# A change to a kernel

A Trainium2 kernel in Tile. Each change is traced through the code before it is run; then its result is given, and at the end why.

## The inputs

From the reference program:

~~~python
D_MODEL = 1024
BATCH = 1
SEQ = 2048
DEPTH = 1
CHUNK = 64
N_MIXERS = 2
N_RWKV = (DEPTH + N_MIXERS - 1) // N_MIXERS
N_GLA = DEPTH // N_MIXERS
D_FF = 4 * D_MODEL
NORM_EPS = 1e-5
RWKV_HEAD = 64
RWKV_HEADS = D_MODEL // RWKV_HEAD
N_SHIFT_MIX = 6
DECAY_LORA = max(32, int(round(1.8 * D_MODEL ** 0.5 / 32)) * 32)
A_LORA = max(32, int(round(1.8 * D_MODEL ** 0.5 / 32)) * 32)
GATE_LORA = max(32, int(round(0.6 * D_MODEL ** 0.8 / 32)) * 32)
GN_EPS = 1e-5 * RWKV_HEAD
GLA_HEADS = 4
GLA_QK = D_MODEL // 2
GLA_V = D_MODEL
GLA_DK = GLA_QK // GLA_HEADS
GLA_DV = GLA_V // GLA_HEADS
GLA_GATE_LORA = 16
GLA_GATE_NORMALIZER = 16.0
GLA_IN = 2 * GLA_QK + 2 * GLA_V + GLA_GATE_LORA
kernel_name = "rwkv7_gla_interleaved_hybrid"
_drawn_inputs = setup_inputs
def setup_inputs(seed: int = 0) -> dict:
    key = jax.random.key(seed)
    ks = jax.random.split(key, 32)
    f32 = jnp.float32
    def nrm(k, shape, scale):
        return jax.random.normal(k, shape, f32) * scale
    D = D_MODEL
    return {
        "x": nrm(ks[0], (BATCH, SEQ, D), 1.0),
        "norm_mix_g": 1.0 + nrm(ks[1], (DEPTH, D), 0.02),
        "norm_ffn_g": 1.0 + nrm(ks[2], (DEPTH, D), 0.02),
        "mlp_up": nrm(ks[3], (DEPTH, D, D_FF), D ** -0.5),
        "mlp_down": nrm(ks[4], (DEPTH, D_FF, D), D_FF ** -0.5),
        "rwkv_mu": jax.random.uniform(ks[5], (N_RWKV, N_SHIFT_MIX, D), f32),
        "rwkv_w_rkv": nrm(ks[6], (N_RWKV, 3, D, D), D ** -0.5),
        "rwkv_w0": nrm(ks[7], (N_RWKV, D), 1.0),
        "rwkv_w1": nrm(ks[8], (N_RWKV, D, DECAY_LORA), D ** -0.5),
        "rwkv_w2": nrm(ks[9], (N_RWKV, DECAY_LORA, D), 0.1 * DECAY_LORA ** -0.5),
        "rwkv_a0": nrm(ks[10], (N_RWKV, D), 0.1),
        "rwkv_a1": nrm(ks[11], (N_RWKV, D, A_LORA), D ** -0.5),
        "rwkv_a2": nrm(ks[12], (N_RWKV, A_LORA, D), 0.1 * A_LORA ** -0.5),
        "rwkv_g1": nrm(ks[13], (N_RWKV, D, GATE_LORA), D ** -0.5),
        "rwkv_g2": nrm(ks[14], (N_RWKV, GATE_LORA, D), GATE_LORA ** -0.5),
        "rwkv_k_k": 0.85 + nrm(ks[15], (N_RWKV, D), 0.02),
        "rwkv_k_a": 1.0 + nrm(ks[16], (N_RWKV, D), 0.02),
        "rwkv_r_k": nrm(ks[17], (N_RWKV, RWKV_HEADS, RWKV_HEAD), 0.1),
        "rwkv_lnx_w": 1.0 + nrm(ks[18], (N_RWKV, D), 0.02),
        "rwkv_lnx_b": nrm(ks[19], (N_RWKV, D), 0.02),
        "rwkv_w_o": nrm(ks[20], (N_RWKV, D, D), D ** -0.5),
        "gla_w_in": nrm(ks[21], (N_GLA, D, GLA_IN), D ** -0.5),
        "gla_w_gk2": nrm(ks[22], (N_GLA, GLA_GATE_LORA, GLA_QK), GLA_GATE_LORA ** -0.5),
        "gla_b_gk2": nrm(ks[23], (N_GLA, GLA_QK), 0.1),
        "gla_gnorm_g": 1.0 + nrm(ks[24], (N_GLA, GLA_DV), 0.02),
        "gla_w_o": nrm(ks[25], (N_GLA, GLA_V, D), GLA_V ** -0.5),
        "final_g": 1.0 + nrm(ks[26], (D,), 0.02),
    }
def setup_inputs(seed=0):
    import zlib
    import numpy as np
    out = dict(_drawn_inputs(seed))
    spreads = {}
    factors = {'norm_ffn_g': 9.527,
     'rwkv_w1': 8.0,
     'rwkv_w2': 8.0,
     'rwkv_k_k': 200.0,
     'rwkv_k_a': 5.045,
     'rwkv_lnx_w': 43.894,
     'rwkv_lnx_b': 40.767,
     'final_g': 22.292}
    for name, (base, spread) in spreads.items():
        noise = np.random.default_rng([zlib.crc32(name.encode()), seed]).standard_normal(out[name].shape)
        drawn = base * np.exp(spread * noise) if base else spread * noise
        out[name] = __import__('jax').numpy.asarray(drawn.astype(out[name].dtype))
    for name, factor in factors.items():
        out[name] = (out[name] * factor).astype(out[name].dtype)
    return out
~~~

## The kernel

This version passes the check below. Parts that the changes do not touch are left out, as marked.

~~~python
import math
from contextlib import ExitStack, nullcontext
import concourse.bass as bass
import concourse.tile as tile
from concourse import mybir
from concourse.masks import make_identity
from concourse._compat import with_exitstack
F32 = mybir.dt.float32
F32R = mybir.dt.float32r
AF = mybir.ActivationFunctionType
ALU = mybir.AluOpType
AX = mybir.AxisListType
PSUM = bass.MemoryType.PSUM
DRAM = bass.MemoryType.DRAM
P = 128
T = 2048
D = 1024
KT = D // P
FT = 4 * D // P
NH = 16
TB = 512
NB = T // TB
WIN = 128
NWB = TB // WIN
CH = 32
NC = WIN // CH
KAPPA = math.exp(-0.5)
SHIFT = KAPPA * WIN / 2
NORM_EPS = 1e-5
GN_EPS = 1e-5 * 64
(V_G, V_MR, V_MK, V_MV, V_MW, V_MA, V_MG, V_W0, V_A0, V_KK, V_KA, V_RK, V_FFN, V_FIN) = range(14)
@with_exitstack
def trunk(ctx: ExitStack, tc, xt, vecs, lnw, lnb, wr, wk, wv, w1a1, w2, a2,
          g1m, g1t, g2m, g2t, wo, up, down, outT):
    nc = tc.nc
    const = ctx.enter_context(tc.tile_pool(name="const", bufs=1))
    dram = ctx.enter_context(tc.tile_pool(name="dram", bufs=1, space=DRAM))
    ident = const.tile([P, P], F32, tag="ident", name="ident")
    make_identity(nc, ident)
    id4 = const.tile([P, 32], F32, tag="id4", name="id4")
    for q in range(4):
        nc.gpsimd.tensor_copy(id4[32 * q:32 * q + 32], ident[32 * q:32 * q + 32, 32 * q:32 * q + 32])
    vec = const.tile([P, 14, KT], F32, tag="vec", name="vec")
    nc.sync.dma_start(vec, vecs)
    d_ar = [dram.tile([NWB, P, KT, NC, 64], F32, tag=f"d_ar{i}", name=f"d_ar{i}") for i in range(NB)]
    d_bk = [dram.tile([NWB, P, KT, NC, 64], F32, tag=f"d_bk{i}", name=f"d_bk{i}") for i in range(NB)]
    d_ec = [dram.tile([P, KT, NWB], F32, tag=f"d_ec{i}", name=f"d_ec{i}") for i in range(NB)]
    d_v = [dram.tile([TB, 2, 512], F32, tag=f"d_v{i}", name=f"d_v{i}") for i in range(NB)]
    d_bon = [dram.tile([P, NWB, 16], F32, tag=f"d_bon{i}", name=f"d_bon{i}") for i in range(NB)]
    d_g = [dram.tile([TB, 2, 512], F32, tag=f"d_g{i}", name=f"d_g{i}") for i in range(NB)]
    d_hn = [dram.tile([P, KT, TB + 1], F32, tag=f"d_hn{i}", name=f"d_hn{i}") for i in range(NB)]
    class Env:
        def __init__(self, sb, ps, **k):
            self.sb, self.ps = sb, ps
            self.__dict__.update(k)
    def wload(e, src, name, rows=P, cols=512, dup=False, tag="w", pool=None):
        bufs = e.wb if tag == "w" else 2
        raw = e.sb.tile([P, 512], F32, tag="wraw", name=f"{name}_w", bufs=e.wr)
        if dup:
            nc.sync.dma_start(raw[0:rows, 0:cols], src)
            nc.sync.dma_start(raw[rows:2 * rows, 0:cols], src)
            rows = 2 * rows
        else:
            nc.sync.dma_start(raw[0:rows, 0:cols], src)
        hi = (pool or e.sb).tile([P, 512], F32R, tag=tag + "h", name=f"{name}_wh", bufs=bufs)
        lo = (pool or e.sb).tile([P, 512], F32R, tag=tag + "l", name=f"{name}_wl", bufs=bufs)
# ... lines 67 to 71 left out
    def wkept(e, src, key, name, keep):
        t = e.sb.tile([P, 2, 512], F32R, tag="w", name=f"{name}_wt", bufs=e.wb)
        if key in d_w:
            nc.sync.dma_start(t.bitcast(F32), d_w[key])
        else:
            raw = e.sb.tile([P, 512], F32, tag="wraw", name=f"{name}_w", bufs=e.wr)
# ... lines 78 to 82 left out
            if keep:
                d_w[key] = dram.tile([P, 2, 512], F32, tag=f"d_{key}", name=f"d_{key}")
                stores.append((d_w[key], t.bitcast(F32)))
        return t[:, 0, :], t[:, 1, :]
    def mm3(out, lhs, rhs, first, last):
        nc.tensor.matmul(out, lhs[0], rhs[0], start=first, stop=False)
        nc.tensor.matmul(out, lhs[0], rhs[1], start=False, stop=False)
        nc.tensor.matmul(out, lhs[1], rhs[0], start=False, stop=last)
    def split(e, src, name):
        hi = e.sb.tile([P, TB], F32R, tag="sh", name=f"{name}h", bufs=e.xb)
        lo = e.sb.tile([P, TB], F32R, tag="sl", name=f"{name}l", bufs=e.xb)
        nc.scalar.copy(hi, src)
        nc.vector.tensor_tensor(lo, src, hi, ALU.subtract)
        return hi, lo
    ones32 = const.tile([P, 33], F32, tag="ones32", name="ones32")
    nc.vector.memset(ones32[:, 0:32], 1.0)
    nc.vector.memset(ones32[:, 32:33], 1.0 / 32.0)
    def norm_sum(h, name, sb, ps, tag, tb, nb=1, late=False, stag="rb"):
        s = sb.tile([P, TB], F32, tag=stag, name=f"{name}c", bufs=1)
        if late:
            pss = ps.tile([P, TB], F32, tag=tag, name=f"{name}s", bufs=nb)
            for k in range(KT):
                sq = sb.tile([P, TB], F32, tag="t0", name=f"{name}q{k}", bufs=tb)
                nc.scalar.activation(sq, h[k], AF.Square)
                j = k % 4
                nc.tensor.matmul(pss[32 * j:32 * j + 32], ones32[:, 0:32], sq, start=(k < 4), stop=(k >= 4),
                                 skip_group_check=True, tile_position=(0, 32 * j))
            nc.scalar.copy(s, pss)
            return s, ones32[:, 32:33]
        else:
            nc.scalar.activation(s, h[0], AF.Square)
            for k in range(1, KT):
                sq = sb.tile([P, TB], F32, tag="t0", name=f"{name}q{k}", bufs=tb)
# ... lines 116 to 118 left out
    def norm_root(so, name, sb, ps, tag, nb=1):
        s, one = so
        pt = ps.tile([P, NWB], F32, tag=tag, name=f"{name}t", bufs=nb)
        for tt in range(NWB):
            nc.tensor.matmul(pt[:, tt:tt + 1], s[:, tt * P:tt * P + P], one, start=(tt == 0), stop=True, skip_group_check=True)
        rs = sb.tile([P, NWB], F32, tag="rs", name=f"{name}r", bufs=2)
        nc.vector.tensor_scalar(out=rs, in0=pt, scalar1=1.0 / D, scalar2=NORM_EPS, op0=ALU.mult, op1=ALU.add)
        nc.vector.reciprocal(rs, rs)
        nc.scalar.sqrt(rs, rs)
        return rs
    def norm_rows(rs, name, ps, tag, nb=1):
        pb = ps.tile([P, TB], F32, tag=tag, name=f"{name}b", bufs=nb)
        for tt in range(NWB):
            nc.tensor.matmul(pb[:, tt * P:tt * P + P], rs[:, tt:tt + 1].to_broadcast((P, P)), ident,
                             start=(tt == 0), stop=True, skip_group_check=True)
        return pb
    def norm(h, name, sb, ps, tag, tb, nb=1, late=False, stag="rb"):
        return norm_rows(norm_root(norm_sum(h, name, sb, ps, tag, tb, nb, late, stag), name, sb, ps, tag, nb), name, ps, tag, nb)
    ommu = const.tile([P, 6, KT], F32, tag="ommu", name="ommu")
    nc.vector.tensor_scalar(out=ommu, in0=vec[:, V_MR:V_MR + 6, :], scalar1=-1.0, scalar2=1.0, op0=ALU.mult, op1=ALU.add)
    def mixed(e, hk, vmu, name, parts=True):
        res = []
        for k in range(KT):
            h = hk(k)
            if parts:
                x32 = e.sb.tile([P, TB], F32, tag="t0", name=f"{name}_{k}", bufs=e.tb)
            elif e.xw:
                x32 = e.sb.tile([P, TB], F32, tag="x32", name=f"{name}_{k}", bufs=e.xw)
            else:
                if k == 0:
                    xall = e.sb.tile([P, KT, TB + 1], F32, tag="hn", name=f"{name}_all")
                x32 = xall[:, k, 0:TB]
            nc.scalar.activation(x32, h[:, 1:TB + 1], AF.Copy, scale=ommu[:, vmu - V_MR, k:k + 1])
            nc.vector.scalar_tensor_tensor(x32, h[:, 0:TB], vec[:, vmu, k:k + 1], x32, ALU.mult, ALU.add)
            res.append(split(e, x32, f"{name}_{k}") if parts else x32)
        return res
    def wraw(e, src, name, cols=512):
        w = e.sb.tile([P, 512], F32, tag="wraw", name=name, bufs=e.wr)
        nc.sync.dma_start(w[:, 0:cols], src)
        return w
    def reload_hn(e, i, name):
        def hk(k):
            h = e.sb.tile([P, TB + 1], F32, tag="xs", name=f"{name}{i}_{k}", bufs=e.xs)
            nc.sync.dma_start(h, d_hn[i][:, k, :])
            return h
        return hk
    def v_proj(e, i, hk, parts=True):
        xs_ = mixed(e, hk, V_MV, f"xv{i}", parts)
        for par in range(2):
            pv = [e.ps.tile([P, 512], F32, tag="mm", name=f"pv{i}_{par}_{tt}", bufs=e.mm) for tt in range(NWB)]
            for k in range(KT):
                w = (wload if parts else wraw)(e, wv[par, k], f"v{i}_{par}_{k}")
                for tt in range(NWB):
                    c = slice(tt * P, tt * P + P)
                    if parts:
                        mm3(pv[tt], (xs_[k][0][:, c], xs_[k][1][:, c]), w, k == 0, k == KT - 1)
                    else:
                        nc.tensor.matmul(pv[tt], xs_[k][:, c], w, start=(k == 0), stop=(k == KT - 1))
                yield
            for tt in range(NWB):
                vs = e.sb.tile([P, TB + 1], F32, tag="xs" if parts and tt % 2 else "vs", name=f"vs{i}_{par}_{tt}", bufs=2)[:, 0:512]
                nc.scalar.copy(vs, pv[tt])
                nc.gpsimd.dma_start(d_v[i][tt * P:tt * P + P, par, :], vs)
    def g_proj(e, i, hk):
        xs_ = mixed(e, hk, V_MG, f"xg{i}", False)
        pt = e.ps.tile([P, TB], F32, tag="mm", name=f"pt{i}", bufs=e.mm)
        w = wraw(e, g1t, f"g1t{i}", cols=256)
        for k in range(KT):
            j = k % 4
            nc.tensor.matmul(pt[32 * j:32 * j + 32], w[:, k * 32:k * 32 + 32], xs_[k], start=(k < 4), stop=(k >= 4),
                             skip_group_check=True, tile_position=(0, 32 * j))
        ts = e.sb.tile([P, TB], F32, tag="t0", name=f"ts{i}", bufs=e.tb)
        nc.scalar.copy(ts, pt)
        yield
        pg = e.ps.tile([P, TB], F32, tag="mm", name=f"pg{i}", bufs=e.mm)
        for hf in range(2):
            w = wraw(e, g1m[hf], f"g1{i}_{hf}")
            for kk in range(4):
                k = hf * 4 + kk
                nc.tensor.matmul(pg, w[:, kk * P:kk * P + P], xs_[k], start=(k == 0), stop=(k == KT - 1))
        pt = e.ps.tile([P, TB], F32, tag="mm", name=f"pu{i}", bufs=e.mm)
        nc.tensor.matmul(pt[0:32], id4, ts, start=True, stop=True)
        yield
        s32 = e.sb.tile([P, TB], F32, tag="t0", name=f"sg{i}", bufs=e.tb)
        nc.scalar.activation(s32, pg, AF.Sigmoid)
        G = split(e, s32, f"sg{i}")
        t32 = e.sb.tile([P, TB], F32, tag="t0", name=f"st{i}", bufs=e.tb)
        nc.scalar.activation(t32[0:32], pt[0:32], AF.Sigmoid)
        G3 = e.sb.tile([P, TB], F32R, tag="G3", name=f"G3{i}")
        nc.scalar.copy(G3[0:32], t32[0:32])
        nc.vector.tensor_tensor(G3[32:64], t32[0:32], G3[0:32], ALU.subtract)
        nc.scalar.copy(G3[64:96], t32[0:32])
        for par in range(2):
            w = wload(e, g2m[par], f"g2{i}_{par}")
            raw = e.sb.tile([P, 512], F32, tag="wraw", name=f"g2t{i}_{par}", bufs=e.wr)
            for q in range(3):
                nc.sync.dma_start(raw[32 * q:32 * q + 32], g2t[par])
            w3 = e.sb.tile([P, 512], F32R, tag="wh", name=f"g23{i}_{par}", bufs=e.wb)
            nc.scalar.copy(w3[0:96], raw[0:96])
            nc.vector.tensor_tensor(w3[64:96], raw[64:96], w3[64:96], ALU.subtract)
            for tt in range(NWB):
                c = slice(tt * P, tt * P + P)
                pm = e.ps.tile([P, 512], F32, tag="mm", name=f"pm{i}_{par}_{tt}", bufs=e.mm)
                mm3(pm, (G[0][:, c], G[1][:, c]), w, True, False)
                nc.tensor.matmul(pm, G3[0:96, c], w3[0:96], start=False, stop=True)
                gs = e.sb.tile([P, TB + 1], F32, tag="vs", name=f"gs{i}_{par}_{tt}", bufs=2)[:, 0:512]
                nc.scalar.copy(gs, pm)
                nc.gpsimd.dma_start(d_g[i][tt * P:tt * P + P, par, :], gs)
            yield
    pm_, pe_ = ExitStack(), ExitStack()
    am = pm_.enter_context(tc.tile_pool(name="am", bufs=1, side="right"))
    psm = pm_.enter_context(tc.tile_pool(name="psm", bufs=1, space=PSUM, side="right"))
    ae = pe_.enter_context(tc.tile_pool(name="ae", bufs=1))
    pse = pe_.enter_context(tc.tile_pool(name="pse", bufs=1, space=PSUM))
    e = Env(am, psm, wb=3, wr=3, xb=10, tb=3, mm=4, xw=0, xs=2)
    hn = am.tile([P, KT, TB + 1], F32, tag="hn", name="hn")
    nc.gpsimd.memset(hn[:, :, 0:1], 0.0)
    kappa_b = ae.tile([P, 2], F32, tag="kappa_b", name="kappa_b")
    nc.gpsimd.memset(kappa_b[:, 0:1], SHIFT)
    nc.gpsimd.memset(kappa_b[:, 1:2], -SHIFT)
    half = ae.tile([P, 4, KT], F32, tag="half", name="half")
    for n, v in enumerate((V_KK, V_W0, V_A0, V_KA)):
        nc.vector.tensor_scalar_mul(half[:, n, :], vec[:, v, :], 0.5)
    omka = ae.tile([P, KT], F32, tag="omka", name="omka")
    nc.vector.tensor_scalar(out=omka, in0=half[:, 3, :], scalar1=-1.0, scalar2=1.0, op0=ALU.mult, op1=ALU.add)
    ones = ae.tile([P, WIN], F32, tag="ones", name="ones")
    nc.gpsimd.memset(ones, 1.0)
    selk = ae.tile([P, 2, 32], F32, tag="selk", name="selk")
# ... lines 247 to 250 left out
    selb = ae.tile([P, KT, P], F32R, tag="selb", name="selb")
    sel16 = ae.tile([P, 2, KT], F32, tag="sel16", name="sel16")
    selb32 = ae.tile([P, KT, 2, 64], F32, tag="ag", name="selb32")
# ... lines 254 to 263 left out
    cum = ae.tile([P, 4, NWB, WIN + 1], F32, tag="cum", name="cum")
# ... lines 265 to 267 left out
    def head(i):
        t0 = i * TB
        if i > 0:
            nc.vector.tensor_copy(hn[:, :, 0:1], hn[:, :, TB:TB + 1])
        xs = [hn[:, k, 1:TB + 1] for k in range(KT)]
        for k in range(KT):
            nc.sync.dma_start(xs[k], xt[k, :, t0:t0 + TB])
        psB = norm(xs, f"a{i}", am, psm, "mm", e.tb, e.mm, i == 0, "nsum")
        for k in range(KT):
            nc.vector.scalar_tensor_tensor(xs[k], xs[k], vec[:, V_G, k:k + 1], psB, ALU.mult, ALU.mult)
            yield k
        nc.gpsimd.dma_start(d_hn[i], hn)
    def lora(i):
        psL = psm.tile([P, TB], F32, tag="mm", name=f"psL{i}", bufs=e.mm)
        for hf in range(2):
            wl = am.tile([P, 512], F32, tag="wraw", name=f"wl{i}_{hf}", bufs=e.wr)
            nc.sync.dma_start(wl, w1a1[hf])
            wm = am.tile([P, 512], F32, tag="wsm", name=f"wm{i}_{hf}", bufs=1)
            ws = am.tile([P, 4, 2, 64], F32, tag="wsc", name=f"ws{i}_{hf}", bufs=1)
# ... lines 287 to 291 left out
            for kk in range(4):
                k = hf * 4 + kk
                nc.tensor.matmul(psL, wm[:, kk * P:kk * P + P], hn[:, k, 1:TB + 1], start=(k == 0), stop=False)
                nc.tensor.matmul(psL, ws[:, kk].rearrange("p a b -> p (a b)"), hn[:, k, 0:TB], start=False, stop=(k == KT - 1))
        tw = am.tile([P, TB], F32, tag="t0", name=f"tw{i}", bufs=e.tb)
        TW = ae.tile([P, TB], F32R, tag="TW", name=f"TW{i}", bufs=2)
        TA = ae.tile([P, TB], F32R, tag="TA", name=f"TA{i}", bufs=2)
# ... lines 299 to 304 left out
    RB = 8
    KB = 10
    def r_proj(i, then):
        rr = rks[i][0]
        xs_ = mixed(e, hn_of, V_MR, f"xr{i}")
        for m in range(KT):
            if m == AHEAD:
                then()
            pm = psm.tile([P, TB], F32, tag="mm", name=f"pr{i}_{m}", bufs=e.mm)
            for hf in range(2):
                w = wload(e, wr[m, hf], f"r{i}_{m}_{hf}")
                for kk in range(4):
                    k = hf * 4 + kk
                    mm3(pm, (w[0][:, kk * P:kk * P + P], w[1][:, kk * P:kk * P + P]), xs_[k], k == 0, k == KT - 1)
            rr.append(ae.tile([P, TB], F32, tag="rr", name=f"rr{i}_{m}", bufs=RB))
            nc.scalar.copy(rr[m], pm)
            yield
    def headsum(ps_, rows, half_):
        for j in range(4):
            nc.tensor.matmul(ps_[32 * j:32 * j + 32], selk[:, half_, :], rows[4 * half_ + j], start=(half_ == 0), stop=(half_ == 1),
                             skip_group_check=True, tile_position=(0, 32 * j))
    def k_proj(i, start=None):
        kr = []
        psN = pse.tile([P, TB], F32, tag="sumn", name=f"psN{i}", bufs=1)
        rks[i] = [[], kr, psN]
        sqs = []
        xs_ = mixed(e, (lambda k: (next(start), hn[:, k, :])[1]) if start else hn_of, V_MK, f"xk{i}")
        if start:
            run(start)
        for m in range(KT):
            pm = psm.tile([P, TB], F32, tag="mm", name=f"pk{i}_{m}", bufs=e.mm)
# ... lines 336 to 340 left out
            kr.append(ae.tile([P, TB], F32, tag="kr", name=f"kr{i}_{m}", bufs=KB))
            nc.scalar.copy(kr[m], pm)
            sqs.append(ae.tile([P, TB], F32, tag="sq", name=f"sq{i}_{m}", bufs=4))
# ... lines 344 to 347 left out
    def epilogue(i):
        rr, kr, psN = rks[i]
        TW, TA = tws[i]
        nn = ae.tile([P, TB], F32, tag="nn", name=f"nn{i}")
# ... lines 352 to 354 left out
        nh = ae.tile([P, TB], F32R, tag="nh", name=f"nh{i}")
        nl = ae.tile([P, TB], F32R, tag="nl", name=f"nl{i}")
# ... lines 357 to 359 left out
        ec = ae.tile([P, KT, NWB], F32, tag="ec", name=f"ec{i}")
        psO = pse.tile([P, TB], F32, tag="sumo", name=f"psO{i}", bufs=1)
        for hf in range(2):
            w2p = wload(e, w2[hf], f"w2{i}_{hf}", rows=64, dup=True, tag="w2", pool=ae)
            a2p = wload(e, a2[hf], f"a2{i}_{hf}", rows=64, dup=True, tag="w2", pool=ae)
            ag = ae.tile([P, 4, TB], F32, tag="ag", name=f"ag{i}_{hf}")
            for mm in range(4):
                m = hf * 4 + mm
                c = slice(mm * P, mm * P + P)
                pz = pse.tile([P, TB], F32, tag="ez", name=f"pz{i}_{m}", bufs=1)
                nc.tensor.matmul(pz, w2p[0][:, c], TW, start=True, stop=False)
                nc.tensor.matmul(pz, w2p[1][:, c], TW, start=False, stop=True)
                nc.scalar.activation(cum[:, mm, :, 1:WIN + 1], pz.rearrange("p (w t) -> p w t", w=NWB), AF.Tanh,
                                     scale=0.5, bias=half[:, 1, m:m + 1])
# ... lines 374 to 376 left out
                pq = pse.tile([P, TB], F32, tag="ez", name=f"pq{i}_{m}", bufs=1)
                nc.tensor.matmul(pq, a2p[0][:, c], TA, start=True, stop=False)
                nc.tensor.matmul(pq, a2p[1][:, c], TA, start=False, stop=True)
                nc.scalar.activation(ag[:, mm, :], pq, AF.Tanh, scale=0.5, bias=half[:, 2, m:m + 1])
            yield
            for mm in range(4):
                m = hf * 4 + mm
                ex = ae.tile([P, NWB, WIN + 1], F32, tag="ex", name=f"ex{i}_{m}")
                ei = ae.tile([P, NWB, WIN], F32, tag="ei", name=f"ei{i}_{m}")
# ... lines 386 to 388 left out
                pn = pse.tile([P, TB], F32, tag="bc", name=f"pn{i}_{m}")
                nc.tensor.matmul(pn, selb[:, m, :], nh, start=True, stop=False)
                nc.tensor.matmul(pn, selb[:, m, :], nl, start=False, stop=True)
                kkn = ae.tile([P, TB], F32, tag="kkn", name=f"kkn{i}_{m}", bufs=1)
                nc.vector.scalar_tensor_tensor(kkn, kr[m], half[:, 0, m:m + 1], pn, ALU.mult, ALU.mult)
                ar = ae.tile([P, NWB, NC, 64], F32, tag="arbk", name=f"ar{i}_{m}", bufs=3)
                bk = ae.tile([P, NWB, NC, 64], F32, tag="arbk", name=f"bk{i}_{m}", bufs=3)
                def v4(t):
                    return t.rearrange("p (w c t) -> p w c t", w=NWB, c=NC)
# ... lines 398 to 404 left out
                km = ae.tile([P, TB], F32, tag="km", name=f"km{i}_{m}", bufs=2)
# ... lines 406 to 415 left out
        so = ae.tile([P, TB], F32, tag="nn", name=f"so{i}")
        nc.scalar.copy(so, psO)
        pb = pse.tile([P, NWB, 16], F32, tag="bc", name=f"pb{i}")
        for tt in range(NWB):
            nc.tensor.matmul(pb[:, tt, :], so[:, tt * P:tt * P + P], sel16.rearrange("p a m -> p (a m)"),
                             start=(tt == 0), stop=True, skip_group_check=True)
        bon = ae.tile([P, NWB, 16], F32, tag="bon", name=f"bon{i}")
        nc.vector.tensor_copy(bon, pb)
        nc.gpsimd.dma_start(d_bon[i], bon)
        yield
    def run(g):
        for _ in g:
            pass
    def interleave(main, side, pattern):
        n = iter(pattern)
        for _ in main:
            for _ in range(next(n, 0)):
                next(side, None)
    def ahead(i):
        if i < NB:
            run(head(i))
            lora(i)
    AHEAD = 3
    PATR = (1, 1, 1, 1, 1, 1, 0, 0)
    PATK = (0, 1, 1, 1, 1, 1, 1, 0)
    PATV = (1, 1, 1, 1, 1, 1, 1, 1, 1, 1, 1, 1, 0, 0, 0, 0)
    def hn_of(k):
        return hn[:, k, :]
    start = head(0)
    g = k_proj(0, start)
    next(g)
    lora(0)
    run(g)
    run(v_proj(e, 0, hn_of))
    for i in range(NB - 1):
        side = epilogue(i)
        interleave(r_proj(i, lambda: ahead(i + 1)), side, PATR)
        interleave(k_proj(i + 1), side, PATK)
        run(side)
    side = epilogue(NB - 1)
    interleave(r_proj(NB - 1, lambda: None), side, PATR)
    interleave(v_proj(e, NB - 1, hn_of), side, PATV)
    run(side)
    run(g_proj(e, 0, reload_hn(e, 0, "g")))
    pe_.close()
    bq = ctx.enter_context(tc.tile_pool(name="bq", bufs=1))
    psb = ctx.enter_context(tc.tile_pool(name="psb", bufs=1, space=PSUM))
    lnwb = bq.tile([P, D], F32, tag="lnwb", name="lnwb")
    nc.sync.dma_start(lnwb, lnw.to_broadcast((P, D)))
    lnbb = bq.tile([P, D], F32, tag="lnbb", name="lnbb")
    nc.sync.dma_start(lnbb, lnb.to_broadcast((P, D)))
    mask = bq.tile([P, 64], F32, tag="mask", name="mask")
    nc.gpsimd.memset(mask, 1.0)
    for q in range(4):
        r = slice(32 * q, 32 * q + 32)
        nc.gpsimd.affine_select(out=mask[r, 0:32], in_=mask[r, 0:32], compare_op=ALU.is_gt, fill=0.0, base=0,
                                pattern=[[1, 32]], channel_multiplier=-1)
        nc.gpsimd.affine_select(out=mask[r, 32:64], in_=mask[r, 32:64], compare_op=ALU.is_ge, fill=0.0, base=0,
                                pattern=[[1, 32]], channel_multiplier=-1)
    for q in (0, 2):
        nc.gpsimd.memset(mask[32 * q:32 * q + 32, 0:32], 0.0)
    M = bq.tile([P, 32, 32], F32, tag="M", name="M")
    nc.gpsimd.memset(M, 0.0)
    NS = NC + 1
    suv = [[bq.tile([P, 8, 64], F32, tag=f"suv{a}{b}", name=f"suv{a}{b}") for b in range(2)] for a in range(NS)]
    for a in range(NS):
        for b in range(2):
            nc.vector.memset(suv[a][b], 0.0)
    NLS = 2
    ls0 = [bq.tile([P, 8, 64], F32, tag=f"ls0{b}", name=f"ls0{b}") for b in range(2)]
    ls1 = bq.tile([P, 8, 64], F32, tag="ls1", name="ls1")
    ls = [ls0, [ls1, ls1]]
    for b in range(2):
        r = slice(64 * b, 64 * b + 64)
        nc.vector.tensor_copy(ls0[b][r], ident[r, r].unsqueeze(1).to_broadcast((64, 8, 64)))
    xbd = bq.tile([P, 4, NC, P], F32, tag="xbd", name="xbd")
    nc.gpsimd.memset(xbd, 0.0)
    zts = {}
    made = {}
    EARLY = 10
    CB = 1
    HP3 = 0
    SLACK = 4
    SLACK2 = 2
    class Win:
        pass
    def b_pre(w, r, bp, ps, cfg):
        i, wd = divmod(w, NWB)
        Le = bp.tile([P, 8, NC, 64], F32, tag="Le", name=f"Le{w}", bufs=cfg["l"])
        Lo = bp.tile([P, 8, NC, 64], F32, tag="Lo", name=f"Lo{w}", bufs=cfg["l"])
        bk = bp.tile([P, 8, NC, 64], F32, tag="Bk", name=f"Bk{w}", bufs=cfg["l"])
        ec = bp.tile([P, KT], F32, tag="ecw", name=f"ecw{w}", bufs=cfg["l"])
        bon = bp.tile([P, 16], F32, tag="bonw", name=f"bonw{w}", bufs=2)
# ... lines 509 to 513 left out
        sy = bp.tile([P, 8, NC, 32], F32, tag="sys", name=f"sy{w}")
        for c in range(0, NC, 2):
            sct = ps.tile([P, 2, 2, 4, 64], F32, tag="st", name=f"sc{w}_{c}")
            sce, sco = sct[:, 0], sct[:, 1]
            for e2 in range(2):
                for k in range(4):
                    for (sc, L, rw, hf, cl) in ((sce, Le, 0, 0, 64), (sco, Lo, 64, 0, 0), (sce, Le, 0, 1, 0), (sco, Lo, 64, 1, 64)):
                        p, rr = 4 * hf + k, slice(rw, rw + 64)
                        nc.tensor.matmul(sc[cl:cl + 64, e2, k, :], bk[rr, p, c + e2, :], L[rr, p, c + e2, :],
                                         start=(e2 + k == 0), stop=True, skip_group_check=True, tile_position=(rw, cl))
            c2 = slice(c, c + 2)
            for n, sc in enumerate((sce, sco)):
                nc.scalar.copy(sy[0:96, 4 * n:4 * n + 4, c2, :].rearrange("s p c t -> s c p t"), sc[0:96, :, :, 0:32])
            for (sc, L, cl, hf, to) in ((sce, Le, 64, 0, 64), (sce, Le, 0, 1, 64), (sco, Lo, 0, 0, 0), (sco, Lo, 64, 1, 0)):
# ... lines 528 to 532 left out
    def b_solve(w, r, bp):
# ... lines 534 to 537 left out
        tmp = bp.tile([P, 256], F32, tag="tmp", name=f"tmp{w}")
# ... lines 539 to 546 left out
    def b_inv(w, bp):
        iv = bp.tile([P, 8, NC, 32], F32, tag="sys", name=f"iv{w}")
        nc.vector.transpose(iv[0:96].rearrange("s p c t -> s t (p c)"), M[0:96])
        for q in range(4):
            r = slice(32 * q, 32 * q + 32)
            src = slice(64 * (q // 2), 64 * (q // 2) + 32)
            hq = slice(4 * (q % 2), 4 * (q % 2) + 4)
            (nc.vector.tensor_copy if q % 2 else nc.scalar.copy)(xbd[r, :, :, r], iv[src, hq])
    def together(first, producers):
        for p in producers:
            tc.add_manual_dep(first.ins, p.ins.name,
                              mybir.DependencyInfo(mybir.DependencyClass.Sync, mybir.DependencyReason.DATA), reason="run")
    def b_chunk(w, c, r, bp, ps, cfg):
        i, wd = divmod(w, NWB)
        Le, Lo, bk, ec = r.Le, r.Lo, r.bk, r.ec
        n = w * NC + c
        S = suv[n % NS]
# ... lines 564 to 568 left out
        if c % 2 == 0:
            for hf in range(2):
                pb = ps.tile([P, 4, P], F32, tag="pre", name=f"pb{w}_{c}_{hf}", bufs=cfg["pre"])
# ... lines 572 to 578 left out
        pw = ps.tile([P, 4, 64], F32, tag="chain", name=f"pw{w}_{c}", bufs=CB)
        for k in range(4):
            for (L, Sx, q, p) in ((Le, S[0], 0, 4 + k), (Lo, S[1], 1, k), (Le, S[0], 2, k), (Lo, S[1], 3, 4 + k)):
                mm = nc.tensor.matmul(pw[32 * q:32 * q + 32, k, :], L[:, p, c, 0:32], Sx[:, p, :], start=(k == 0), stop=True,
                                      skip_group_check=True, tile_position=(0, 32 * q))
                if q == 0 and k == 0:
                    together(mm, made.pop("S", ()))
        ws = bp.tile([P, 4, 64], F32, tag="ws", name=f"ws{w}_{c}", bufs=2)
        nc.vector.tensor_copy(ws, pw)
        pu = ps.tile([P, 4, 64], F32, tag="chain", name=f"pu{w}_{c}", bufs=CB)
        for k in range(4):
            for cl in (0, 64):
                nc.tensor.matmul(pu[cl:cl + 64, k, :], xbd[:, k, c, cl:cl + 64], ws[:, k, :], start=(k == 0), stop=True,
                                 skip_group_check=True, tile_position=(0, cl))
        us_ = [nc.vector.tensor_copy(S[0][64:96, 0:4], pu[64:96]), nc.scalar.copy(S[1][0:32, 0:4], pu[32:64]),
               nc.vector.tensor_copy(S[0][64:96, 4:8], pu[0:32]), nc.scalar.copy(S[1][0:32, 4:8], pu[96:128])]
        if c == 0:
            r.st = ps.tile([P, 2, 8, 64], F32, tag="st", name=f"st{w}")
        for k in range(4):
            for par, hf, cl in ((0, 0, 0), (1, 0, 64), (0, 1, 64), (1, 1, 0)):
                p = 4 * hf + k
                r0 = 0 if c == 0 else 64 - 64 * par
                rw = slice(0, P) if c == 0 else slice(r0, r0 + 64)
                mm = nc.tensor.matmul(r.st[cl:cl + 64, par, k, :], lsc[par][rw, p, :], S[par][rw, p, :], start=(c == 0 and k == 0), stop=True,
                                      skip_group_check=True, tile_position=(r0, cl))
                if us_:
                    together(mm, us_)
                    us_ = None
        for par, hf, cl in ((0, 0, 0), (1, 0, 64), (0, 1, 64), (1, 1, 0)):
            rw = slice(64 * par, 64 * par + 64)
            ph = slice(4 * hf, 4 * hf + 4)
            src = r.st[cl:cl + 64, par, 0:4, :]
            if c == NC - 1:
                ev = nc.vector.tensor_tensor(Sn[par][rw, ph], src, ec[rw, ph].unsqueeze(2).to_broadcast((64, 4, 64)), ALU.mult)
            else:
                ev = nc.scalar.copy(Sn[par][rw, ph], src)
            made.setdefault("S", []).append(ev)
    def b_chain(w, r, bp, ps, cfg):
        for c in range(NC):
            with tc.high_priority(cfg["hp"]) if cfg["hp"] else nullcontext():
                b_chunk(w, c, r, bp, ps, cfg)
            yield
    def b_y(w, r, ps):
        yt = ps.tile([P, 2, 8, 64], F32, tag="st", name=f"y{w}")
        r.y = [yt[:, 0], yt[:, 1]]
        for par, L in ((0, r.Le), (1, r.Lo)):
            for p in range(8):
                for c in range(NC):
                    nc.tensor.matmul(r.y[par][32 * c:32 * c + 32, p, :], L[:, p, c, 32:64], suv[(w * NC + c) % NS][par][:, p, :],
                                     start=(p == 0), stop=True, skip_group_check=True, tile_position=(0, 32 * c))
    def b_fin(w, r, bp, ps, cfg):
        i, wd = divmod(w, NWB)
        bon = r.bon
        if wd == 0:
            zts[i] = [(bp if i % 2 else zq).tile([P, 4, TB], F32, tag=f"zh{i % 2}{q}", name=f"zt{i}_{q}") for q in range(2)]
        zt = zts[i]
        ycs = []
        for par, y in enumerate(r.y):
            vb = bp.tile([P, 8, 64], F32, tag="vb", name=f"vb{w}_{par}")
            gb = bp.tile([P, 8, 64], F32, tag="gb", name=f"gb{w}_{par}")
# ... lines 639 to 643 left out
            st = bp.tile([P, 2, 8], F32, tag="st", name=f"st{w}_{par}", bufs=2)
            nc.vector.tensor_reduce(st[:, 0, :], y, AX.X, ALU.add)
            nc.vector.tensor_scalar_mul(st[:, 0, :], st[:, 0, :], 1.0 / 64)
            yc = bp.tile([P, 8, 64], F32, tag="yc", name=f"yc{w}_{par}", bufs=cfg["yc"])
# ... lines 648 to 663 left out
            for pr, yc, _ in ycs:
                pz = ps.tile([P, 4, P], F32, tag=("pre", "chain")[pr], name=f"pz{w}_{pr}")
                ycf = yc.rearrange("p h v -> p (h v)")
                for k in range(4):
                    mm = nc.tensor.transpose(pz[:, k, :], ycf[:, k * P:k * P + P], ident)
                    if k == 0 and not pzs:
                        together(mm, [ycs[-1][2]])
                pzs.append(pz)
            for (pr, _, _), pz in zip(ycs, pzs):
                nc.scalar.copy(zt[pr][:, :, wd * WIN:wd * WIN + WIN], pz)
            ycs = []
    def stage_b(i, bp, ps, cfg):
        w0, w1 = i * NWB, (i + 1) * NWB
        r = Win()
        yield from b_pre(w0, r, bp, ps, cfg)
        yield from b_solve(w0, r, bp)
        for w in range(w0, w1):
            b_inv(w, bp)
            for _ in range(cfg["slack"]):
                yield
            nxt = Win()
            early = cfg["l"] > 1 and w + 1 < w1
            if early:
                yield from b_pre(w + 1, nxt, bp, ps, cfg)
            yield from b_chain(w, r, bp, ps, cfg)
            b_y(w, r, ps)
            yield from b_fin(w, r, bp, ps, cfg)
            if w + 1 < w1:
                if not early:
                    yield from b_pre(w + 1, nxt, bp, ps, cfg)
                yield from b_solve(w + 1, nxt, bp)
            r = nxt
    p0 = ExitStack()
    b0 = p0.enter_context(tc.tile_pool(name="b0", bufs=1))
    side = stage_b(0, b0, psb, dict(l=2, pre=1, hp=0, slack=SLACK2, yc=2, late=1))
    for _ in range(EARLY):
        next(side)
    pm_.close()
    zq = ctx.enter_context(tc.tile_pool(name="zq", bufs=1, side="right"))
    with ExitStack() as pf:
        fp = pf.enter_context(tc.tile_pool(name="fp", bufs=1, side="right"))
        psf = pf.enter_context(tc.tile_pool(name="psf", bufs=1, space=PSUM, side="right"))
        FILL = (("v", 1), ("g", 1), ("g", 2), ("g", 3), ("v", 2))
        VS = (None, False, False)
        e = Env(fp, psf, wb=2, wr=4 if True in VS else 6, xb=8 if True in VS else 1, tb=2, mm=4, xw=8 if True in VS else 16, xs=2)
        BU = 2.5
        acc = 0.0
        for f, i in FILL:
            for _ in (v_proj if f == "v" else g_proj)(e, i, reload_hn(e, i, f), *((VS[i],) if f == "v" else ())):
                acc += BU
                while acc >= 1.0:
                    acc -= 1.0
                    next(side, None)
        for _ in side:
            pass
    p0.close()
    bp = ctx.enter_context(tc.tile_pool(name="bp", bufs=1))
    cp = ctx.enter_context(tc.tile_pool(name="cp", bufs=1, side="right"))
    ps = ctx.enter_context(tc.tile_pool(name="cps", bufs=1, space=PSUM, side="right"))
    e = Env(cp, ps, wb=5, wr=3, xb=8)
    FG = 4
    UB = 5
    MM = 4
    def c_out(i):
        t0 = i * TB
        zt = zts[i]
        zs = [split(e, zt[k // 4][:, k % 4, :], f"z{i}_{k}") for k in range(KT)]
        hh = [(bp if i % 2 else zq).tile([P, 4, TB], F32, tag=f"zh{i % 2}{q}", name=f"h{i}_{q}") for q in range(2)]
        h = hs[i] = [hh[m // 4][:, m % 4, :] for m in range(KT)]
        for m in range(KT):
            po = ps.tile([P, TB], F32, tag="mm", name=f"po{i}_{m}", bufs=MM)
            for hf in range(2):
                w = wkept(e, wo[m, hf], "", f"o{i}_{m}_{hf}", False)
                for kk in range(4):
                    k = hf * 4 + kk
                    mm3(po, (w[0][:, kk * P:kk * P + P], w[1][:, kk * P:kk * P + P]), zs[k], k == 0, k == KT - 1)
            nc.sync.dma_start(h[m], xt[m, :, t0:t0 + TB])
            nc.vector.tensor_add(h[m], po, h[m])
            if i == 0 and m > 0:
                c_split(h, m - 1)
            yield
        if i == 0:
            c_split(h, KT - 1)
    def c_split(h, k):
        hi = cp.tile([P, TB], F32R, tag="sh", name=f"hn0_{k}h", bufs=e.xb)
        lo = cp.tile([P, TB], F32R, tag="sl", name=f"hn0_{k}l", bufs=e.xb)
        nc.scalar.activation(hi, h[k], AF.Copy, scale=vec[:, V_FFN, k:k + 1])
        nc.vector.scalar_tensor_tensor(lo, h[k], vec[:, V_FFN, k:k + 1], hi, ALU.mult, ALU.subtract)
        nss.setdefault(0, []).append((hi, lo))
    def c_norm(i):
        h = hs[i]
        rb = c_rows(i, norm_root(norm_sum(h, f"n{i}", cp, psb, "pre", 2), f"n{i}", cp, psb, "pre"), "n")
        ns = nss[i] = []
        for k in range(KT):
            n32 = cp.tile([P, TB], F32, tag="t0", name=f"hn{i}_{k}", bufs=2)
            nc.vector.scalar_tensor_tensor(n32, h[k], vec[:, V_FFN, k:k + 1], rb, ALU.mult, ALU.mult)
            ns.append(split(e, n32, f"hn{i}_{k}"))
    def c_rows(i, rs, nm):
        rb = cp.tile([P, TB], F32, tag="rb", name=f"{nm}B{i}")
        nc.scalar.copy(rb, norm_rows(rs, f"{nm}{i}", psb, "pre"))
        return rb
    def c_up(i, f):
        ns = nss[i]
        pu = ps.tile([P, TB], F32, tag="mm", name=f"pu{i}_{f}", bufs=MM)
# ... lines 768 to 778 left out
    def c_act(i, f, pu):
        rl = cp.tile([P, TB], F32, tag="rl", name=f"rl{i}_{f}", bufs=1)
        if i == 0:
            nc.vector.scalar_tensor_tensor(rl, pu, 0.0, rbs[i], ALU.max, ALU.mult)
        else:
            nc.scalar.activation(rl, pu, AF.Relu)
        nc.scalar.activation(rl, rl, AF.Square)
        uh = cp.tile([P, TB], F32R, tag="uh", name=f"uh{i}_{f}", bufs=UB)
        ul = cp.tile([P, TB], F32R, tag="ul", name=f"ul{i}_{f}", bufs=UB)
        nc.scalar.copy(uh, rl)
        nc.vector.tensor_tensor(ul, rl, uh, ALU.subtract)
        return uh, ul
    def c_down(i, g, mh, us):
        h = hs[i]
        ws_ = [wkept(e, down[g * FG + f, mh], f"d{g * FG + f}_{mh}", f"d{i}_{g}_{f}_{mh}", i == 1) for f in range(FG)]
        for mm in range(4):
            m = mh * 4 + mm
            pd = ps.tile([P, TB], F32, tag="mm", name=f"pd{i}_{g}_{m}", bufs=MM)
            for f in range(FG):
                mm3(pd, (ws_[f][0][:, mm * P:mm * P + P], ws_[f][1][:, mm * P:mm * P + P]), us[f], f == 0, f == FG - 1)
            nc.vector.tensor_add(h[m], h[m], pd)
    def c_sum(i):
        return norm_sum(hs[i], f"f{i}", cp, psb, "pre", 2, 1, i == NB - 1)
    def c_final(i, rs):
        h = hs[i]
        rb = c_rows(i, rs, "f")
        for k in range(KT):
            nc.vector.scalar_tensor_tensor(h[k], h[k], vec[:, V_FIN, k:k + 1], rb, ALU.mult, ALU.mult)
            (nc.sync if i == NB - 1 else nc.gpsimd).dma_start(outT[k, :, i * TB:i * TB + TB], h[k])
            if k % 2:
                yield
    hs, nss, rbs = {}, {}, {}
    def phase_c():
        yield from c_out(0)
        so, fin = None, iter(())
        for i in range(NB):
            us, pu = [], None
            for f in range(FG):
                if i == 0 and f == 0:
# ... lines 818 to 820 left out
                if i == 0 and f == 1:
                    pu1 = c_up(i, f)
                    us += [c_act(i, 0, pu), c_act(i, 1, pu1)]
                else:
                    us.append(c_act(i, f, c_up(i, f)))
                if f == 1 and i > 0:
# ... lines 827 to 830 left out
            for g in range(FT // FG):
                last = g + 1 == FT // FG
                nxt = [] if last else [c_act(i, g * FG + FG, c_up(i, g * FG + FG))]
                c_down(i, g, 0, us)
                next(fin, None)
                yield
                if last and i + 1 < NB:
                    yield "complete"
                    yield from c_out(i + 1)
                    c_norm(i + 1)
                    yield i + 2
                c_down(i, g, 1, us)
                next(fin, None)
                yield
                us = nxt
                if not last:
                    for f in range(1, FG):
                        us.append(c_act(i, g * FG + FG + f, c_up(i, g * FG + FG + f)))
                        yield
            so = c_sum(i)
        for _ in c_final(NB - 1, norm_root(so, f"f{NB - 1}", cp, psb, "pre")):
            pass
    cfg = dict(l=1, pre=1, hp=HP3, slack=SLACK, yc=2, late=2)
    FRAC = 0.93
    steps = NWB * (4 + 6 + NC + SLACK) + 4 * NWB
    spread = steps / (FRAC * (8 + 40))
    side = stage_b(1, bp, psb, cfg)
    acc = 0.0
    for step in phase_c():
        if step == "complete":
            for _ in side:
                pass
        elif step and step < NB:
            side = stage_b(step, bp, psb, cfg)
            spread = steps / (FRAC * 40)
            acc = 0.0
        acc += spread
        while acc >= 1.0:
            acc -= 1.0
            next(side, None)
def _layout(inp):
    import numpy as np
    def c(a):
        return np.ascontiguousarray(a)
# ... lines 875 to 881 left out
    def lhs(w):
        w = np.asarray(w)
        k, m = w.shape
        return c(w.reshape(2, k // 256, P, m // P, P).transpose(3, 0, 2, 1, 4).reshape(m // P, 2, P, k // 2))
# ... lines 886 to 889 left out
    return {
# ... lines 891 to 893 left out
        "lnb": c(np.asarray(inp["rwkv_lnx_b"])[0][eo].reshape(1, D)),
        "wr": lhs(wrkv[0]),
        "wk": lhs(wrkv[1]),
        "wv": c(wrkv[2][:, eo].reshape(KT, P, 2, 512).transpose(2, 0, 1, 3)),
# ... lines 898 to 908 left out
def kernel(**inputs):
    import numpy as np
    import concourse.bacc as bacc
    from concourse.bass_utils import run_bass_kernel_spmd
    nc = bacc.Bacc("TRN2", target_bir_lowering=False, num_devices=1)
    arrays, args = {}, []
    for name, a in _layout(inputs).items():
        arrays[f"in_{name}"] = a
        args.append(nc.dram_tensor(f"in_{name}", a.shape, mybir.dt.from_np(a.dtype), kind="ExternalInput").ap())
    args.append(nc.dram_tensor("out_0", (KT, P, T), F32, kind="ExternalOutput").ap())
# ... lines 919 to 924 left out
~~~

## The check

Each version is built for the chip and then run in the instruction-level simulator with its race detector on. The run must end, and the outputs must be finite and agree with the reference within bounds. A version can fail by a data race, a semaphore race, a deadlock, NaN or inf, wrong values, a read of memory that it has not written, or a refusal by the build. The simulator fills memory that was never written with NaN and refuses most reads of bytes that still belong to an earlier tile. Tile gives a tile its slot at its first write; tiles of one tag take their slots in the order in which the code first writes them, while other ready work may be reordered; a deadlock over slots is found when the kernel is built.

## Change 1, to the kernel above

~~~diff
--- before.py
+++ after.py
@@ -1,4 +1,5 @@
 import math
+from itertools import islice
 from contextlib import ExitStack, nullcontext
 import concourse.bass as bass
 import concourse.tile as tile
@@ -179,6 +180,8 @@
                 vs = e.sb.tile([P, TB + 1], F32, tag="xs" if parts and tt % 2 else "vs", name=f"vs{i}_{par}_{tt}", bufs=2)[:, 0:512]
                 nc.scalar.copy(vs, pv[tt])
                 nc.gpsimd.dma_start(d_v[i][tt * P:tt * P + P, par, :], vs)
+            if not parts:
+                yield
     def g_proj(e, i, hk):
         xs_ = mixed(e, hk, V_MG, f"xg{i}", False)
         pt = e.ps.tile([P, TB], F32, tag="mm", name=f"pt{i}", bufs=e.mm)
@@ -456,7 +459,6 @@
     interleave(r_proj(NB - 1, lambda: None), side, PATR)
     interleave(v_proj(e, NB - 1, hn_of), side, PATV)
     run(side)
-    run(g_proj(e, 0, reload_hn(e, 0, "g")))
     pe_.close()
     bq = ctx.enter_context(tc.tile_pool(name="bq", bufs=1))
     psb = ctx.enter_context(tc.tile_pool(name="psb", bufs=1, space=PSUM))
@@ -703,13 +705,17 @@
     with ExitStack() as pf:
         fp = pf.enter_context(tc.tile_pool(name="fp", bufs=1, side="right"))
         psf = pf.enter_context(tc.tile_pool(name="psf", bufs=1, space=PSUM, side="right"))
-        FILL = (("v", 1), ("g", 1), ("g", 2), ("g", 3), ("v", 2))
-        VS = (None, False, False)
-        e = Env(fp, psf, wb=2, wr=4 if True in VS else 6, xb=8 if True in VS else 1, tb=2, mm=4, xw=8 if True in VS else 16, xs=2)
-        BU = 2.5
+        e = Env(fp, psf, wb=2, wr=6, xb=1, tb=2, mm=4, xw=16, xs=2)
+        gens = {}
+        for i in range(NB):
+            gens["g", i] = g_proj(e, i, reload_hn(e, i, "g"))
+            if 0 < i < NB - 1:
+                gens["v", i] = v_proj(e, i, reload_hn(e, i, "v"), False)
+        FILL = (("v", 1), ("g", 0), ("v", 1), ("g", 1), ("g", 2), ("v", 2), ("g", 3), ("v", 2))
+        BU = 2.2
         acc = 0.0
-        for f, i in FILL:
-            for _ in (v_proj if f == "v" else g_proj)(e, i, reload_hn(e, i, f), *((VS[i],) if f == "v" else ())):
+        for key in FILL:
+            for _ in islice(gens[key], KT + 1 if key[0] == "v" else None):
                 acc += BU
                 while acc >= 1.0:
                     acc -= 1.0
~~~

### Trace

1. The diff, hunk by hunk.
 - The import adds `islice`.
 - `v_proj` gains a `yield` after the four `d_v` stores of each `par`, only when `parts` is false.
 - `run(g_proj(e, 0, ...))` before `pe_.close()` goes. It wrote `d_g[0]` using pools `am` and `psm`.
 - The fill block builds generators `gens`, adds `g_proj` of block 0 in `fp`/`psf`, cuts each `v_proj` into two slices of `KT + 1`, and lowers `BU` from 2.5 to 2.2. Tags touched are `xs`, `x32`, `wraw`, `wh`, `wl`, `t0`, `G3`, `sh`, `sl`, `vs` and PSUM `mm`. DRAM tiles written are `d_g[0..3]` and `d_v[1..2]`.

2. Slice lengths. For `parts=False`, `v_proj` yields once per k (8) and once after the stores, so 9 per `par`. `islice(gens["v",1], 9)` takes exactly nine items and leaves the generator paused after the stores of par 0. The second slice takes nine more and ends after the stores of par 1; no statement follows that yield. Both halves of `d_v[1]` and `d_v[2]` are therefore emitted. `islice(..., None)` drains `g_proj`. Its yields are one after `ts`, one after the `pu` matmul, and one per par, so 4. The call with `parts=True` through `PATV` sees the same 16 yields as before.

3. Does holding `v_proj` open exhaust `x32`? `xw=16`. v1 takes slots 0-7 and still reads them in its second half. g0 takes 8-15. The second v1 slice is emitted before g1. g1, g2, v2 and g3 each find eight slots whose readers were emitted earlier, and the last v2 slice reads v2's own tiles, which nobody rewrites. No allocation waits on a reader emitted after it, so no slot cycle forms here.

4. PSUM `mm` has 4 slots. At the pause of v1 all four `pv` tiles of par 0 have been copied by `nc.scalar.copy(vs, pv[tt])`, and par 1's are created only after resumption. g0's `pt`, `pg`, `pu` and `pm` tiles rotate through freed slots. Each tile's accumulation completes within its own emission. This closes.

5. Generator binding and pools. `e`, `i` and the `hk` closure are passed as arguments, so the loop variable is captured by value. Bodies start lazily inside the `fp` context. `d_hn[0]` is written by `nc.gpsimd.dma_start(d_hn[i], hn)` in `head(0)`, long before. `id4` is a constant. All g0 tags already exist in `fp` through g1-g3 with identical shapes, so SBUF does not grow. Operand dtypes and engines are those of g1.

6. The removed call was the only writer of `d_g[0]`. Who reads it, and when? `b_fin` creates `gb` (a `[P, 8, 64]` tile per parity, the shape of a `d_g` row block) beside `vb`; the lines filling it are left out. `d_g` has no other visible use, and stage b of block 0 must consume the gate of block 0. Question: is g0's store emitted before window 0's `b_fin`?

7. Emission count of the writer. `for _ in range(EARLY): next(side)` gives 10 steps of `stage_b(0)` before any fill. Then nine v1 trips at 2.2 add floor(19.8) = 19, for 29 steps before g0's first instruction. After g0's first three yields, 12 trips have given floor(26.4) = 26, so 36 side steps precede the par 1 store. The par 0 store comes before g0's third yield, after 11 trips: floor(24.2) = 24, so 34 steps.

8. Emission count of the reader. Yields inside `b_pre`, `b_solve` and `b_fin` are in left-out parts, but the printed `steps = NWB * (4 + 6 + NC + SLACK) + 4 * NWB` gives the per-window budget: 4 for `b_pre`, 6 for `b_solve`, NC = 4 for `b_chain`, the slack, and 4 for `b_fin`. `EARLY = 10` equals 4 + 6, consistent. For block 0, with `slack=SLACK2` = 2 and `l=2`: 10 steps for pre and solve, 2 slack, 4 for the early `b_pre(1)`, 4 for the chain, total 20. Step 21 enters `b_y(0)` and `b_fin(0)`, and with `late=1` in place of the 2 behind the printed budget its three yields end at step 23.

9. Placing these together: step 21 is met when 11 fill steps have been given, on v1's fifth trip (2.2 * 5 = 11.0, or the sixth if rounding leaves the accumulator just under). At that point g0's generator has not been started, and no instruction writing `d_g[0]` exists. Even if the gate load sits after one of `b_fin`'s yields, steps 21 to 23 precede step 29. Both parities of window 0 thus load gates too early.

10. How robust is this to unseen yields? Safety would need the first `b_fin` load after step 34 for par 0 and 36 for par 1, about 14 more yields than the budget gives. If `b_pre` yields less than 4, the reader moves earlier. Windows 1 to 3 come later: each adds pre, solve, slack, chain and fin, about 20 steps, so window 1's `b_fin` begins near step 41, after g0. The fault is thus confined to window 0.

11. Can the scheduler repair it? Dependencies follow the order in which accesses are traced. A load traced before its store gets no read-after-write edge; the later store would instead wait for that load. `d_g[0]` is a DRAM tile with its own tag, and no store to it is traced before the load, so the load meets a tile without written contents. In the former code the removed `run(g_proj(e, 0, ...))` preceded `stage_b(0)` altogether, which supplied that order.

12. Other blocks: g1, g2, g3 and v1, v2 finish inside the fill, while `stage_b(1)` starts only in phase c. `d_v[0]` and `d_v[3]` are written in the earlier phase. These close.

13. Weighing: slots, banks, slices and operands close. The remaining finding is window 0's gate load, emitted around side step 21 while the writer starts after step 29. It rests on the printed step budget, since the exact yields are left out. The forecast is a read of never-written `d_g[0]`, met before NaN could reach an output.

Verdict before the run: it reads memory that it has not written, or goes out of bounds (chance of passing: 17 in 100).

### Result

The version produced NaN or inf.

~~~text
NonfiniteError: d_g0_92 has 65536 nan elements, 100%
~~~

## Trying a fix

Step 9 found it. `d_g0` is `d_g[0]`; 65536 elements are 128 rows by 512 columns, one parity of a window's gate, all unwritten, hence 100% NaN. `FILL` can start with `("g", 0)`; alternating g and v afterwards keeps each `v_proj` split.

~~~diff
--- before.py
+++ after.py
@@ -712,5 +712,5 @@
             if 0 < i < NB - 1:
                 gens["v", i] = v_proj(e, i, reload_hn(e, i, "v"), False)
-        FILL = (("v", 1), ("g", 0), ("v", 1), ("g", 1), ("g", 2), ("v", 2), ("g", 3), ("v", 2))
+        FILL = (("g", 0), ("v", 1), ("g", 1), ("v", 1), ("g", 2), ("v", 2), ("g", 3), ("v", 2))
         BU = 2.2
         acc = 0.0
~~~

The par 0 and par 1 stores of `d_g[0]` now follow 14 and 16 side steps, ahead of window 0's `b_fin` near step 21. In `x32`, g0 takes slots 0-7, v1 8-15, g1 0-7; g2 is emitted after the readers of g1 and after v1's second slice, so no slot cycle forms. PSUM `mm` is evacuated at every switch. The remaining risk is that the left-out yields are fewer than budgeted, or that another fault was hidden. Chance of passing: 88 in 100.

The patched version passed the check.

The pass confirms that block 0's gates are stored before they are loaded, and that the new `x32` order builds; it does not settle the exact step counts, which lean on left-out yields, and no chip was tried. The patch cures the fault. Both `v_proj` splits, the pools and `BU = 2.2` stay; given up is v1's first slice ahead of g0, and g1 now sits inside v1's pause.

## Why change 1 failed

Tile derives dependencies from the order in which accesses are traced, a rule of the language, so a load traced first gets no edge from a later store. Before the change, the completed call `run(g_proj(e, 0, ...))` stood ahead of `stage_b(0)` and protected these loads. A chip would be harmed too: the load would return whatever HBM held (not run).

The trace in hindsight. The trace reached the real cause. Step 6 found the removed writer, and steps 7 to 9 decided the case by comparing writer steps 29, 34 and 36 with reader step 21; their arithmetic holds. Step 10's figure for window 1 is near enough: 23 + 6 + 2 + 4 + 4 + 1 = 40.

Steps 6, 8, 9 and 10 rested on the left-out lines of `b_pre`, `b_solve` and `b_fin`, with the `steps` formula standing in for them. The message settles that a `d_g[0]` read preceded its store, but not the exact step.

The patched version keeps the same split slices, which supports step 2, and the pools and tags of step 5. It has another `FILL` order, so the slot sequence of step 3 itself was not what passed.

To carry over. When a change moves a producer in the traced order, check for each consumer load that the stores of the bytes it reads are still traced before it; Tile makes a load wait only for stores traced earlier. Where the two are interleaved generators, count the consumer steps emitted before each such store and compare them with the step of the load.
